# A change to a kernel

A Trainium2 kernel in Tile for eight cores. Each change is traced through the code before it is run; then its result is given, and at the end why.

## The inputs

From the reference program:

~~~python
D_MODEL = 1024
BATCH = 1
SEQ = 128
DEPTH = 1
DEC_BATCH = 1
DEC_SEQ = 512
PAST_LEN = 256
GRID_W = 64
D_ATTN = D_MODEL // 2
HEAD_DIM = 64
N_HEADS_A = D_ATTN // HEAD_DIM
WIN_ROWS = 8
WIN_COLS = 16
D_POOL = D_MODEL // 4
POOL_WINDOWS = (2, 4, 8, 16)
POOL_GROUP_DIM = D_POOL // len(POOL_WINDOWS)
D_CONV = D_MODEL // 4
CONV_WIDTH = 31
D_MIX = D_ATTN + D_POOL + D_CONV
D_IN = 3 * D_ATTN + D_POOL + 2 * D_CONV
N_EXPERTS = 16
N_GROUPS = 4
EXPERTS_PER_GROUP = N_EXPERTS // N_GROUPS
TOP_K = 2
D_FF = 512
EPS = 1e-6
kernel_name = "hybrid_natten_pool_conformer_moe_diffusion_step"
_drawn_inputs = setup_float32
def setup_float32(seed: int = 0) -> dict:
    key = jax.random.key(0)
    ks = jax.random.split(key, 32)
    def nrm(k, shape, s):
        return jax.random.normal(k, shape, jnp.float32) * s
    return {
        "x_prompt": nrm(ks[0], (BATCH, SEQ, D_MODEL), 1.0),
        "x_sample": nrm(ks[1], (DEC_BATCH, DEC_SEQ, D_MODEL), 1.0),
        "cache_k": nrm(ks[2], (DEC_BATCH, DEPTH, PAST_LEN, N_HEADS_A, HEAD_DIM), 1.0),
        "cache_v": nrm(ks[3], (DEC_BATCH, DEPTH, PAST_LEN, N_HEADS_A, HEAD_DIM), 1.0),
        "c": nrm(ks[4], (DEC_BATCH, D_MODEL), 1.0),
        "c_ctx": nrm(ks[5], (D_MODEL,), 1.0),
        "w_ada": nrm(ks[6], (DEPTH, D_MODEL, 6 * D_MODEL), 0.5 * D_MODEL ** -0.5),
        "b_ada": nrm(ks[7], (DEPTH, 6 * D_MODEL), 0.02),
        "norm1_g": 1.0 + nrm(ks[8], (DEPTH, D_MODEL), 0.1),
        "norm2_g": 1.0 + nrm(ks[9], (DEPTH, D_MODEL), 0.1),
        "w_in": nrm(ks[10], (DEPTH, D_MODEL, D_IN), D_MODEL ** -0.5),
        "w_out": nrm(ks[11], (DEPTH, D_MIX, D_MODEL), D_MIX ** -0.5),
        "rpb": nrm(ks[12], (DEPTH, N_HEADS_A, 2 * WIN_ROWS - 1, 2 * WIN_COLS - 1), 0.1),
        "pool_w": nrm(ks[13], (DEPTH, len(POOL_WINDOWS), POOL_GROUP_DIM, POOL_GROUP_DIM), POOL_GROUP_DIM ** -0.5),
        "pool_scale": 1.0 + nrm(ks[14], (DEPTH, D_POOL), 0.1),
        "conv_w": nrm(ks[15], (DEPTH, CONV_WIDTH, D_CONV), CONV_WIDTH ** -0.5),
        "conv_b": nrm(ks[16], (DEPTH, D_CONV), 0.02),
        "conv_ln_g": 1.0 + nrm(ks[17], (DEPTH, D_CONV), 0.1),
        "conv_ln_b": nrm(ks[18], (DEPTH, D_CONV), 0.02),
        "conv_pw_w": nrm(ks[19], (DEPTH, D_CONV, D_CONV), D_CONV ** -0.5),
        "conv_pw_b": nrm(ks[20], (DEPTH, D_CONV), 0.02),
        "w_router": nrm(ks[21], (D_MODEL, N_EXPERTS), D_MODEL ** -0.5),
        "b_router": nrm(ks[22], (N_EXPERTS,), 0.01),
        "moe_w_gate": nrm(ks[23], (DEPTH, N_EXPERTS, D_MODEL, D_FF), D_MODEL ** -0.5),
        "moe_w_up": nrm(ks[24], (DEPTH, N_EXPERTS, D_MODEL, D_FF), D_MODEL ** -0.5),
        "moe_w_down": nrm(ks[25], (DEPTH, N_EXPERTS, D_FF, D_MODEL), D_FF ** -0.5),
        "final_g": 1.0 + nrm(ks[26], (D_MODEL,), 0.1),
    }
def setup_float32(seed=0):
    import zlib
    import numpy as np
    out = dict(_drawn_inputs(seed))
    spreads = {}
    factors = {'cache_k': 3.01,
     'rpb': 8.0,
     'pool_scale': 2.688,
     'conv_b': 6.061,
     'conv_ln_g': 2.879,
     'conv_ln_b': 6.258,
     'conv_pw_b': 8.0}
    for name, (base, spread) in spreads.items():
        noise = np.random.default_rng([zlib.crc32(name.encode()), seed]).standard_normal(out[name].shape)
        drawn = base * np.exp(spread * noise) if base else spread * noise
        out[name] = __import__('jax').numpy.asarray(drawn.astype(out[name].dtype))
    for name, factor in factors.items():
        out[name] = (out[name] * factor).astype(out[name].dtype)
    return out
def setup_inputs():
    return {k: jnp.asarray(v).astype(jnp.bfloat16) for k, v in setup_float32(0).items()}
~~~

## The kernel

This version passes the check below. Parts that the changes do not touch are left out, as marked.

~~~python
import ml_dtypes
import numpy as np
from concourse import bass, mybir
from concourse.libnrt import PhysicalAddress, get_dma_mask_from_physical, logical_to_physical_core_id
BF = mybir.dt.bfloat16
F32 = mybir.dt.float32
A = mybir.AluOpType
ACTF = mybir.ActivationFunctionType
AX = mybir.AxisListType
EPS = 1e-6
NEG = -1e30
NB = 32
CAP = NB
GRP = [list(range(8))]
ALL8 = ("core_a", "core_b", "hbm")
KS = (0, 64, 192, 256)
VOFF = (0, 128, 64, 192, 320, 256, 384)
VIDX = ((0, 1), (2, 3), (3, 4), (5, 6))
def input_shard_spec():
    return {
        "x_prompt": (None, ALL8, None),
        "x_sample": (None, ALL8, None),
# ... lines 23 to 34 left out
def _tables():
# ... lines 36 to 54 left out
    four = np.tile(np.eye(32), (4, 4))
# ... lines 56 to 65 left out
        def full(n):
            m = np.zeros((n, n), np.float32)
            for t in range(n):
                lo = min(max(t - win // 2, 0), n - 1)
                hi = min(max(t + win - win // 2 - 1, 0), n - 1)
                m[lo : hi + 1, t] = 1.0 / (hi - lo + 1)
                m[t, t] -= 1.0
            return m
# ... lines 74 to 81 left out
def kernel(tc, ins, outs):
    nc = tc.nc
    V, S, P, T = nc.vector, nc.scalar, nc.gpsimd, nc.tensor
# ... lines 85 to 90 left out
    rp_d = nc.dram_tensor("rp_scratch", [8, 64, 8], BF)
    g2_d = nc.dram_tensor("g2_scratch", [2, 1024], F32)
# ... lines 93 to 99 left out
    ):
        def ps(name="ps", dt=F32, shape=None):
            return pp.tile(shape or [128, 512], dt, name=name, tag="ps")
        def bcast(ap, shape):
            return ap.broadcast_to(shape)
        def load(out, in_, after=None, eng=None):
            d = (eng or nc.sync).dma_start(out=out, in_=in_)
            if after is not None:
                tc.add_manual_dep(d.ins, after.ins.name, mybir.DependencyInfo(mybir.DependencyClass.Sync, mybir.DependencyReason.DATA), reason="load order")
            return d
        def flag_after(_, name):
            f = cp.tile([1, 8], F32, name=name)
            return P.memset(f[:], 0.0)
        S_pre = cp.tile([128, 1], F32, name="S_pre")
        V.memset(S_pre[:], 0.0)
        ccol = ap_.tile([128, 2], BF, name="ccol")
# ... lines 116 to 118 left out
        xt = ap_.tile([80, 1024], BF, name="xt")
        load(xt[0:64, :], ins["x_sample"][0])
        load(xt[64:80, :], ins["x_prompt"][0])
        wad1 = ap_.tile([128, 2048], BF, name="wad1", tag="F")
        load(wad1[:], ins["w_ada"][0, :, 0:2048])
        idb = cp.tile([128, 128], BF, name="idb")
        load(idb[:], id_d[:, :], eng=nc.gpsimd)
        rpb_s = ap_.tile([15, 31], BF, name="rpb_s")
        load(rpb_s[:], ins["rpb"][0, 0], eng=nc.gpsimd)
        zer = ap_.tile([17, 8, 8], BF, name="zer")
        P.memset(zer[:], 0.0)
        vr2 = ap_.tile([16, 128], BF, name="vr2")
        load(vr2[0:8, :], ins["norm2_g"][0].rearrange("(j p) -> j p", p=128), eng=nc.gpsimd)
        for i, n in enumerate(("conv_ln_g", "conv_ln_b")):
            src = ins[n][0].rearrange("(R q p) -> q R p", R=8, q=2)
            load(vr2[8 + 2 * i : 10 + 2 * i, :].rearrange("q (R p) -> q R p", R=8), src, eng=nc.gpsimd)
        load(vr2[12:14, :], ins["pool_scale"][0].rearrange("(j p) -> j p", p=128), eng=nc.gpsimd)
        load(vr2[14:16, :], ins["conv_pw_b"][0].rearrange("(j p) -> j p", p=128), eng=nc.gpsimd)
        pid = nc.sync.partition_id()
        wi = ap_.tile([128, 8, 288], BF, name="wi", tag="wi")
        w_in = ins["w_in"][0].rearrange("(k p) c -> p k c", p=128)
        def load_wi(o, n, base, stride, after=None):
            load(wi[:, :, o : o + n], w_in[:, :, bass.ds(pid * stride + base, n)], after)
        for a in ((0, 64, 0, 64), (64, 32, 1792, 32), (96, 32, 2048, 32)):
            load_wi(*a)
        load(rp_d[:, 0:16, :].rearrange("r d s -> d r s"), zer[0:16])
        load(rp_d[:, 47:64, :].rearrange("r d s -> d r s"), zer[:])
        vrow = ap_.tile([56, 128], BF, name="vrow")
        load(vrow[0:48, :], ins["b_ada"][0].rearrange("(j p) -> j p", p=128), eng=nc.scalar)
        load(vrow[48:56, :], ins["norm1_g"][0].rearrange("(j p) -> j p", p=128), eng=nc.scalar)
        ones = cp.tile([128, 128], BF, name="ones")
        V.memset(ones[:], 1.0)
        wrm = cp.tile([128, 512], BF, name="wrm")
        V.memset(wrm[:], 0.5)
        o256 = cp.tile([128, 128], BF, name="o256")
        V.memset(o256[:], 1.0 / 256)
        nhalf = cp.tile([128, 1], F32, name="nhalf")
        P.memset(nhalf[:], -0.5)
        cwb = ap_.tile([128, 8, 32], BF, name="cwb")
        P.memset(cwb[:], 0.0)
        def warm(n):
            w = ps("pwm")
            for i in range(n):
                T.matmul(w[:], lhsT=wrm[:, 0:128], rhs=wrm[:], start=i == 0, stop=i == n - 1)
        def exchange(*sends):
            outs_ = [s[0] for s in sends if not callable(s)]
            with tc.collective(replica_groups=GRP, shared_outs=outs_, sems=len(outs_)) as cc:
                sems, waits = iter(cc.sems), []
                for s in sends:
                    if callable(s):
                        s()
                        continue
                    out, in_, kw = s
                    recv = next(sems)
                    waits.append((recv, cc.remote_dma_broadcast_einops(out, in_, remote_sem=recv, **kw), out))
                for recv, inc, out in waits:
                    cc.wait_inc(recv, inc, acquire=[out])
        GATHER = dict(repeat="R p f -> S p R f")
        CHAN = dict(rearrange="R (q p) S f -> S (R p) q f", sizes={"p": 16})
        I32 = mybir.dt.int32
        def half_rstd_of(parts, name):
            r = ap_.tile([80, 1], F32, name=name)
            V.tensor_scalar(r[:], parts[0], parts[1] if len(parts) == 2 else 0.0, 4 * EPS, op0=A.add, op1=A.add)
            y = ap_.tile([80, 1], F32, name=name + "y")
            P.tensor_tensor(y[:], r[:], nhalf[0:80], op=A.pow)
            return y
        ss = ap_.tile([80, 2], F32, name="ss")
        junk = ap_.tile([80, 2, 512], BF, name="junk", tag="H")
        th = ap_.tile([128, 2], F32, name="th")
# ... lines 188 to 190 left out
        scT = ap_.tile([128, 2], BF, name="scT")
# ... lines 192 to 194 left out
        xn = ap_.tile([80, 1024], BF, name="xn")
# ... lines 196 to 206 left out
        rpT = ap_.tile([31, 15], BF, name="rpT")
        S.copy(rpT[:], prt[:])
        mp1 = ap_.tile([128, 32], F32, name="mp1")
        S.copy(mp1[:], pm1[:].rearrange("p j c -> p (j c)"))
        xnT = ap_.tile([128, 640], BF, name="xnT")
        V.tensor_copy(xnT[:, 0:320], pts[0][:].rearrange("p k t -> p (k t)"))
        S.copy(xnT[:, 320:640], pts[1][:].rearrange("p k t -> p (k t)"))
        xg = ap_.tile([128, 8, 640], BF, name="xg", tag="B")
        mg1 = ap_.tile([128, 8, 32], F32, name="mg1")
        go1 = flag_after(exchange((mg1[:], mp1[:], GATHER), (xg[:], xnT[:], GATHER)), "go1")
        vec = ap_.tile([128, 56], F32, name="vec")
# ... lines 218 to 220 left out
        bias = ap_.tile([128, 3, 256], BF, name="bias")
        def load_bias(r, eng):
            load(bias[r::8], bass.AP(rp_d, (7 - r) * 512 + 128, [[8, 16], [-64, 3], [1, 256]]), eng=eng)
# ... lines 224 to 226 left out
        tab = cp.tile([128, tab_np.shape[1]], BF, name="tab")
        load(tab[:], tab_d[:, :], go1)
        ck = ap_.tile([128, 2, 64], BF, name="ck")
        load(ck[:], ins["cache_k"][0, 0, :, 0, :].rearrange("(t p) d -> p t d", p=128), go1)
        cv = ap_.tile([128, 2, 64], BF, name="cv")
# ... lines 232 to 240 left out
        cb = ap_.tile([32, 1], BF, name="cb")
# ... lines 242 to 244 left out
        pww = ap_.tile([128, 2, 256], BF, name="pww")
# ... lines 246 to 248 left out
        plw = ap_.tile([64, 4, 64], BF, name="plw")
        load(plw[:], ins["pool_w"][0].rearrange("g c o -> c g o"), eng=nc.gpsimd)
        band = cp.tile([128, 528], BF, name="band")
        load(band[:], band_d[bass.ds(pid // 2, 1), :, :].squeeze(0), go1)
        wad2 = ap_.tile([128, 4096], BF, name="wad2", tag="E")
# ... lines 254 to 256 left out
        wcp = ap_.tile([128, 4, 1024], BF, name="wcp", tag="G")
        load(wcp[:], w_out[512:1024, :].rearrange("(t p) f -> p t f", p=128), go1)
        yb = ap_.tile([128, 704], BF, name="yb")
        P.memset(yb[:], 0.0)
        pbd = ap_.tile([128, 2, 2, 64], BF, name="pbd")
        P.memset(pbd[:], 0.0)
        st = ap_.tile([128, 2, 5, 128], BF, name="st")
        P.memset(st[:], 0.0)
        seg = ap_.tile([128, 2, 5], F32, name="seg")
# ... lines 266 to 270 left out
        pxt = ps("pxt", BF, [128, 8, 80])
# ... lines 272 to 274 left out
        ve2 = ap_.tile([128, 16], F32, name="ve2")
        V.tensor_scalar(ve2[:, 0:8], pv2[:, 0:8], 2.0, None, op0=A.mult)
        V.tensor_copy(ve2[:, 8:16], pv2[:, 8:16])
        xT = ap_.tile([128, 8, 80], BF, name="xT")
        S.copy(xT[:], pxt[:])
        pwbb = ap_.tile([128, 2], BF, name="pwbb")
        V.tensor_copy(pwbb[:], ve2[:, 14:16])
        m1 = ap_.tile([128, 16, 2], F32, name="m1")
        V.tensor_reduce(m1[:].rearrange("p j c -> p (j c)"), mg1[:].rearrange("p R f -> p f R"), axis=AX.X, op=A.add)
        V.tensor_tensor(m1[:], m1[:], bcast(vec[:, 0:16].unsqueeze(2), [128, 16, 2]), op=A.add)
        a1 = ap_.tile([128, 8, 2], F32, name="a1")
        V.scalar_tensor_tensor(a1[:], m1[:, 8:16, :], 1.0, bcast(vec[:, 48:56].unsqueeze(2), [128, 8, 2]), op0=A.add, op1=A.mult)
        hT = ap_.tile([128, 8, 640], BF, name="hT", tag="A")
# ... lines 288 to 291 left out
        def project(lhsT_of, m):
            zs = ps("zs", F32, [128, 512])
            zp = ps("zp", F32, [128, 128])
            for k in range(8):
                T.matmul(zs[0:m, :], lhsT=lhsT_of(k), rhs=hT[:, k, 0:512], start=k == 0, stop=k == 7)
                T.matmul(zp[0:m, :], lhsT=lhsT_of(k), rhs=hT[:, k, 512:640], start=k == 0, stop=k == 7)
            return zs, zp
        qT = ap_.tile([64, 640], BF, name="qT")
        kv = ap_.tile([128, 640], BF, name="kv")
        uT = ap_.tile([128, 640], BF, name="uT")
        def cr(ap):
            return ap.rearrange("p (r c) -> p c r", r=8)
# ... lines 304 to 306 left out
        tg = ap_.tile([96, 640], BF, name="tg")
        S.activation(tg[64:96, 0:512], zs[96:128, :], ACTF.Tanh, scale=0.5)
        S.activation(tg[64:96, 512:640], zp[96:128, :], ACTF.Tanh, scale=0.5)
        yt = ap_.tile([96, 640], BF, name="yt")
# ... lines 311 to 313 left out
        cdg = ap_.tile([128, 8, 32], BF, name="cdg")
        P.tensor_tensor(cdg[:], cwb[:], bcast(cmask_t.unsqueeze(1), [128, 8, 32]), op=A.mult)
        cbf = ap_.tile([32, 1], F32, name="cbf")
        P.tensor_copy(cbf[:], cb[:])
        def shifted(e, g):
            sl = slice(32 * g, 32 * g + 32)
            e(yb[sl, 15 - g : 527 - g], yt[64:96, 0:512])
            e(yb[sl, 559 - g : 687 - g], yt[64:96, 512:640])
# ... lines 322 to 331 left out
        ckT = ap_.tile([64, 256], BF, name="ckT")
        S.copy(ckT[:], pck[:])
        scs, pes, pTs, rss = {}, {}, {}, {}
        def scores(b):
            sc = scs[b] = ps("sc", F32, [128, 512])
            if b < 4:
                q = qT[:, 128 * b : 128 * b + 128]
                T.matmul(sc[:, 256:512], lhsT=q, rhs=ckT[:], start=True, stop=True)
                T.matmul(sc[:, 0:256], lhsT=flip_t, rhs=bias[:, (0, 1, 1, 2)[b], :], start=True, stop=False)
                T.matmul(sc[:, 0:256], lhsT=q, rhs=kv[0:64, KS[b] : KS[b] + 256], start=False, stop=True)
            else:
                T.matmul(sc[:, 0:128], lhsT=qT[:, 512:640], rhs=kv[0:64, 512:640], start=True, stop=True)
        def row_max(b):
            n = 512 if b < 4 else 128
            nm = ap_.tile([128, 1], F32, name=f"nm{b}")
            V.tensor_reduce(nm[:], scs[b][:, 0:n], axis=AX.X, op=A.max, negate=True)
            pes[b] = ap_.tile([128, n], BF, name=f"pe{b}")
            rss[b] = ap_.tile([128, 1], F32, name=f"rs{b}")
            S.activation(pes[b][:, 0:n], scs[b][:, 0:n], ACTF.Exp, bias=nm[:], scale=1.0, accum_out=rss[b][:])
        def scaled(b):
            n = 512 if b < 4 else 128
            V.reciprocal(rss[b][:], rss[b][:])
            V.tensor_scalar(pes[b][:, 0:n], pes[b][:, 0:n], rss[b][:], None, op0=A.mult)
        def turned(b):
            nt = 4 if b < 4 else 1
            ptr = ps("ptr", BF, [128, 4, 128])
            for i in range(nt):
                T.transpose(ptr[:, i, :], pes[b][:, 128 * i : 128 * i + 128], idb[:])
            pTs[b] = rp.tile([128, 4, 128], BF, name="pT")
            S.copy(pTs[b][:, 0:nt, :], ptr[:, 0:nt, :])
        aT = ap_.tile([96, 8, 80], BF, name="aT")
        def attended(b):
            nt = 4 if b < 4 else 1
            po = ps("po", F32, [64, 128])
            vs = [vt[:, VIDX[b][0], :], vt[:, VIDX[b][1], :], cv[:, 0, :], cv[:, 1, :]] if b < 4 else [vt[:, 7, :]]
            for i in range(nt):
                T.matmul(po[:], lhsT=vs[i], rhs=pTs[b][:, i, :], start=i == 0, stop=i == nt - 1)
            if b < 4:
                V.tensor_copy(aT[0:64, :, 16 * b : 16 * b + 16], po[:].rearrange("p (c r) -> p r c", r=8))
            else:
                V.tensor_copy(aT[0:64, :, 64:80], po[:].rearrange("p (r t) -> p r t", r=8))
# ... lines 373 to 389 left out
        vt = ap_.tile([128, 8, 64], BF, name="vt")
# ... lines 391 to 400 left out
        pwT = ap_.tile([128, 2, 2, 128], BF, name="pwT")
# ... lines 402 to 413 left out
        cvT = ap_.tile([32, 8, 80], BF, name="cvT")
# ... lines 415 to 424 left out
        mp2 = ap_.tile([128, 64], F32, name="mp2")
        mg2 = ap_.tile([128, 8, 64], F32, name="mg2")
# ... lines 427 to 429 left out
        cvr = ap_.tile([128, 2, 80], BF, name="cvr")
        go1b = flag_after(exchange((cvr[:], cvT[:], CHAN), (mg2[:], mp2[:], GATHER)), "go1b")
        wrb = ap_.tile([128, 8, 16], BF, name="wrb")
        load(wrb[:], ins["w_router"].rearrange("(k p) e -> p k e", p=128), go1b)
        idf = cp.tile([128, 128], F32, name="idf")
        load(idf[:], idf_d[:, :], go1b)
        wo = ap_.tile([128, 8, 1024], BF, name="wo", tag="D")
# ... lines 437 to 439 left out
        br = ap_.tile([80, 16], BF, name="br")
        load(br[:], ins["b_router"].unsqueeze(0).broadcast_to([80, 16]), go1b)
        fg = ap_.tile([128, 256], BF, name="fg")
        wg = wp.tile([128, 2, 8, 512], BF, name="wg")
        wu = wp.tile([128, 2, 8, 512], BF, name="wu")
        wd = wp.tile([128, 2, 4, 1024], BF, name="wd")
# ... lines 446 to 450 left out
        ut = ap_.tile([128, 5, 32], BF, name="ut")
# ... lines 452 to 457 left out
        plT = ap_.tile([128, 2, 64], BF, name="plT")
# ... lines 459 to 481 left out
        dv = ap_.tile([128, 2, 80], F32, name="dv")
        V.tensor_tensor(dv[:], cvr[:], bcast(pmu[:].unsqueeze(1), [128, 2, 80]), op=A.subtract)
        dsq = ap_.tile([128, 2, 80], BF, name="dsq")
# ... lines 485 to 489 left out
        rv = ap_.tile([128, 80], F32, name="rv")
        ry = ap_.tile([128, 80], F32, name="ry")
        rt = ap_.tile([128, 80], F32, name="rt")
# ... lines 493 to 519 left out
        atr = ap_.tile([128, 6, 80], BF, name="atr")
# ... lines 521 to 524 left out
        def conv_fold(q, h, copy):
            pw = ps("pw")
            for o in range(2):
                T.matmul(pw[:], lhsT=pwT[:, o, q, :], rhs=wcp[:, 2 + o, 512 * h : 512 * h + 512], start=o == 0, stop=o == 1)
            copy(wo[:, 4 + q, 512 * h : 512 * h + 512], pw[:])
        def pool_fold(q, h, copy):
            pw = ps("pw")
            for t in range(2):
                T.matmul(pw[64 * t : 64 * t + 64, :], lhsT=pbd[:, t, q, :], rhs=wcp[:, t, 512 * h : 512 * h + 512], start=True, stop=True)
            copy(wo[:, 6 + q, 512 * h : 512 * h + 512], pw[:])
# ... lines 535 to 545 left out
        cst = ap_.tile([128, 8], F32, name="cst")
        m2s = ap_.tile([128, 32, 2], F32, name="m2s")
        m2 = ap_.tile([128, 32, 5], F32, name="m2")
# ... lines 549 to 557 left out
        for _ in nxt:
            pass
        tv = ap_.tile([128, 2, 80], F32, name="tv")
        S.activation(tv[:], dv[:], ACTF.Tanh, scale=0.5)
        pool_fold(1, 1, V.tensor_copy)
        cy = ap_.tile([128, 2, 80], BF, name="cy")
        V.scalar_tensor_tensor(cy[:], tv[:], 1.0, dv[:], op0=A.add, op1=A.mult)
        b2f = ap_.tile([128, 8, 80], F32, name="b2f", tag="C")
        def five(a):
            return a.rearrange("p (a b) -> p a b", b=16)
        def wide(a):
            return bcast(a.unsqueeze(2), [128, 5, 16])
        wrf = ap_.tile([128, 8, 16], F32, name="wrf")
        P.tensor_copy(wrf[:], wrb[:])
        P.tensor_copy(b2f[:].rearrange("p k (a b) -> p k a b", b=16), bcast(m2[:, 8:16, :].unsqueeze(3), [128, 8, 5, 16]))
        b2t = ap_.tile([80, 1024], F32, name="b2t", tag="b2t")
        g2r = ap_.tile([2, 1024], F32, name="g2r", tag="E")
        g2p = ap_.tile([128, 2, 256], F32, name="g2p")
        x1p = ap_.tile([128, 3, 256], F32, name="x1p")
        def to_rows(src, dst):
            for hh in range(2):
                px = ps("px", F32, [80, 512])
                for kk in range(4):
                    T.transpose(px[:, 128 * kk : 128 * kk + 128], src[:, 4 * hh + kk, :], idf[:])
                S.copy(dst[:, 512 * hh : 512 * hh + 512], px[:])
        pl_ = ps("pl", F32, [16, 2, 80])
        lgT = ap_.tile([16, 2, 80], F32, name="lgT")
        plt = ps("plt", F32, [80, 2, 16])
        bw = ap_.tile([80, 16], F32, name="bw")
        rhs_tiles = [(q, atr[:, q, :]) for q in range(4)] + [(6, atr[:, 4, :]), (7, atr[:, 5, :]), (4, cy[:, 0, :]), (5, cy[:, 1, :])]
        u2 = ap_.tile([128, 8, 80], F32, name="u2", tag="u2")
        x1 = ap_.tile([128, 8, 80], F32, name="x1")
        xsq = ap_.tile([128, 8, 80], BF, name="xsq")
        pn = ps("pn", F32, [80, 1])
        for hh in range(4):
            py = ps("py", F32, [128, 2, 80])
            for kk in range(2):
                k = 2 * hh + kk
                for i, (t, r) in enumerate(rhs_tiles):
                    if hh == 0 and kk == 0 and i == 6:
                        to_rows(b2f, b2t)
                    T.matmul(py[:, kk, :], lhsT=wo[:, t, 128 * k : 128 * k + 128], rhs=r, start=i == 0, stop=i == 7)
            ks = slice(2 * hh, 2 * hh + 2)
# ... lines 601 to 629 left out
        h2ts = [ap_.tile([80, 512], BF, name=f"h2t{h}") for h in range(2)]
        h2g = ap_.tile([128, 2, 5, 512], BF, name="h2g", tag="B")
        h2u = ap_.tile([80, 512], F32, name="h2u", tag="H")
        gw = ap_.tile([80, 16], F32, name="gw")
        gg = ap_.tile([128, 5, 2], F32, name="gg")
        ROWS = dict(repeat="R (q p) f -> S (R p) q f", sizes={"p": 16})
        V.scalar_tensor_tensor(h2ts[0][:], ph[0][:], r2[:], b2t[:, 0:512], op0=A.mult, op1=A.add)
        def gates():
            lg = ap_.tile([80, 16], F32, name="lg")
            V.scalar_tensor_tensor(lg[:], plt[:, 0, :], r2[:], bw[:], op0=A.mult, op1=A.add)
            aff = ap_.tile([80, 16], F32, name="aff")
# ... lines 641 to 645 left out
            sel = ap_.tile([80, 4, 2, 4], F32, name="sel")
            V.tensor_tensor(sel[:], bcast(aff[:].rearrange("p (g e) -> p g e", g=4).unsqueeze(2), [80, 4, 2, 4]), bcast(br[:].rearrange("p (g e) -> p g e", g=4).unsqueeze(2), [80, 4, 2, 4]), op=A.add)
            pairs = ap_.tile([80, 4, 2, 4], F32, name="pairs")
# ... lines 649 to 651 left out
            gsc = ap_.tile([80, 4], F32, name="gsc")
            V.tensor_reduce(gsc[:], pairs[:].rearrange("p g a b -> p g (a b)"), axis=AX.X, op=A.max)
            gm = ap_.tile([80, 1], F32, name="gm")
            V.tensor_reduce(gm[:], gsc[:], axis=AX.X, op=A.max)
            V.tensor_scalar(gsc[:], gsc[:], gm[:], 1.0, op0=A.is_ge, op1=A.subtract)
            msel = ap_.tile([80, 4, 4], F32, name="msel")
            V.scalar_tensor_tensor(msel[:], bcast(gsc[:].unsqueeze(2), [80, 4, 4]), 1e30, sel[:, :, 0, :], op0=A.mult, op1=A.add)
            top = ap_.tile([80, 8], F32, name="top")
            ms = msel[:].rearrange("p g e -> p (g e)")
            V.max(top[:], ms)
            gsum = ap_.tile([80, 1], F32, name="gsum")
# ... lines 663 to 671 left out
        TG = (0, 32, 48)
        for g in range(3):
            px = ps("px", F32, [128, 256])
# ... lines 675 to 687 left out
        mk = ap_.tile([128, 5, 2], BF, name="mk")
# ... lines 689 to 693 left out
        rk = ap_.tile([128, 5, 2], F32, name="rk")
        V.scalar_tensor_tensor(rk[:], mk[:], -256.0, pos[:, 0], op0=A.mult, op1=A.add)
        oh = ap_.tile([128, 5, 2, 2, NB], BF, name="oh")
        og = ap_.tile([128, 5, 2, 2, NB], BF, name="og")
        it5, im5 = (bcast(t.unsqueeze(1), [128, 10, NB]).rearrange("p (q e) c -> p q e c", e=2) for t in (iota_t, iotam_t))
        ex = ap_.tile([128, 2, 5], F32, name="ex")
        xc = ap_.tile([128, 2, 5], F32, name="xc")
# ... lines 701 to 704 left out
        ov = ap_.tile([128, 5, 2], F32, name="ov")
        om = ap_.tile([128, 5, 2], F32, name="om")
# ... lines 707 to 711 left out
        left = ap_.tile([1, 1], F32, name="left")
        lefti = ap_.tile([1, 1], I32, name="lefti")
        V.tensor_scalar(left[:], xc[0:1, 0, 4:5], xc[0:1, 1, 4:5], -float(CAP), op0=A.max, op1=A.add)
        V.tensor_scalar(lefti[:], left[:], 0.0, None, op0=A.max)
        gh = ap_.tile([128, 5, 2], F32, name="gh")
# ... lines 717 to 719 left out
        xe = ap_.tile([128, 8, 6, 2, NB], BF, name="xe", tag="G")
        pxs = {}
        for ks_ in (range(6), range(6, 8)):
            for k in ks_:
                px = pxs[k] = ps("pxe", F32, [128, 6, 2, NB])
# ... lines 725 to 727 left out
            for k in ks_:
                px = pxs[k]
                for q in range(5):
                    w = h2g[:, k // 4, q, 128 * (k % 4) : 128 * (k % 4) + 128]
                    T.matmul(px[:, 5], lhsT=w, rhs=oh[:, q, 1], start=q == 0, stop=q == 4)
                if k % 2:
                    V.tensor_copy(xe[:, k], px[:])
                else:
                    S.copy(xe[:, k], px[:])
        nleft = nc.values_load(lefti[:], min_val=0, max_val=640)
        kvc = ap_.tile([128, 130], BF, name="kvc")
        kvg = ap_.tile([128, 8, 130], BF, name="kvg")
        pkc = ps("pkc", BF, [128, 64])
        T.transpose(pkc[:], kv[0:64, 512:640], idb[0:64, 0:64])
        S.copy(kvc[:, 0:64], pkc[:])
        P.tensor_copy(kvc[:, 64:128], vt[:, 7, :])
        P.memset(kvc[:, 128:130], 0.0)
        P.tensor_scalar(kvc[0:1, 128:129], left[:], 0.0, None, op0=A.max)
        exchange((kvg[:], kvc[:], GATHER))
        fing = ap_.tile([128, 3, 8, 256], BF, name="fing", tag="D")
        P.memset(fing[:].bitcast(F32), 0.0)
        four = cp.tile([128, 128], F32, name="four")
        V.tensor_scalar(four[:], four_t, 0.25, None, op0=A.mult)
        nc.sync.dma_start(out=outs[2][0, 0, :, :, :], in_=kvg[:, :, 0:64])
        nc.sync.dma_start(out=outs[3][0, 0, :, :, :], in_=kvg[:, :, 64:128])
        hid = ap_.tile([128, 4, 6, 2, NB], BF, name="hid")
        for e in range(2):
            for f in range(4):
                pgu = ps("pgu", F32, [128, 2, 6, NB])
                for i, w in enumerate((wg, wu)):
                    for k in range(8):
                        T.matmul(pgu[:, i], lhsT=w[:, e, k, 128 * f : 128 * f + 128], rhs=xe[:, k, :, e, :], start=k == 0, stop=k == 7)
                tt = rp.tile([128, 6, NB], F32, name="tt")
                S.activation(tt[:], pgu[:, 0], ACTF.Tanh, scale=0.5)
                V.scalar_tensor_tensor(tt[:], tt[:], 1.0, pgu[:, 0], op0=A.add, op1=A.mult)
                V.tensor_tensor(hid[:, f, :, e, :], tt[:], pgu[:, 1], op=A.mult)
                if (e, f) == (1, 0):
                    anyi = ap_.tile([1, 1], I32, name="anyi")
                    V.tensor_reduce(anyi[:], kvg[0:1, :, 128], axis=AX.X, op=A.max)
        anyleft = nc.values_load(anyi[:], min_val=0, max_val=640)
        pst = ps("pst", BF, [128, 5, 128])
# ... lines 769 to 779 left out
        ye = ap_.tile([128, 3, 1024], BF, name="ye", tag="E")
        yy = ap_.tile([128, 5, 1024], BF, name="yy", tag="A")
        def down(t, h, copy):
            pd = ps("pd")
            for f in range(4):
                for j in range(2):
                    for e in range(2):
                        ro = 64 * j + 32 * e
                        T.matmul(pd[ro : ro + 32, :], lhsT=hid[:, f, 2 * t + j, e, :], rhs=wd[:, e, f, 512 * h : 512 * h + 512], start=f == 0, stop=f == 3)
            copy(ye[:, t, 512 * h : 512 * h + 512], pd[:])
        def scatter(q, h, copy):
            pz = ps("pz")
            hs = slice(512 * h, 512 * h + 512)
            if q < 4:
                T.matmul(pz[:], lhsT=st[:, 0, q, :], rhs=ye[:, q // 2, hs], start=True, stop=False)
            T.matmul(pz[:], lhsT=st[:, 1, q, :], rhs=ye[:, 2, hs], start=q == 4, stop=True)
            copy(yy[:, q, hs], pz[:])
# ... lines 797 to 813 left out
        QG = ((0, 1), (2, 3), (4,))
        yr = [ap_.tile([128, len(q), 1024], BF, name=f"yr{g}", tag=("C", "F", "yr2")[g]) for g, q in enumerate(QG)]
        TOK = dict(rearrange="R (S p) q f -> S (R p) q f", sizes={"p": 16})
        exchange(*((yr[g][:, :, c], yy[:, QG[g][0] : QG[g][-1] + 1, c], TOK) for g, c in ((0, slice(0, 1024)), (2, slice(0, 1024)), (1, slice(0, 512)), (1, slice(512, 1024)))))
        def gather_rows(g, src):
            qs = QG[g]
            pc = ps("pc", F32, [128, 256])
            for q in qs:
                e = 1 if g == 2 else q % 2
                for j in range(4):
                    T.matmul(pc[32 * j : 32 * j + 32, :], lhsT=sel_t[:, 32 * e : 32 * e + 32], rhs=src[:, q - qs[0], 256 * j : 256 * j + 256], start=q == qs[0], stop=q == qs[-1])
            return pc
        yx = [ap_.tile([128, len(q), 1024], BF, name=f"yx{g}", tag=("wi", "b2t", "u2")[g]) for g, q in enumerate(QG)]
        with tc.If(anyleft > 0):
            for y in yx:
                V.memset(y[:], 0.0)
            with tc.For_i(0, (nleft + (2 * CAP - 1)) // (2 * CAP), 1):
                V.tensor_scalar(ov[:], ov[:], -float(CAP), None, op0=A.add)
                for j in range(2):
                    V.tensor_tensor(oh[:, :, j], it5, bcast(ov[:].unsqueeze(3), [128, 5, 2, NB]), op=A.is_equal)
                    V.tensor_tensor(og[:, :, j], oh[:, :, j], bcast(gh[:].unsqueeze(3), [128, 5, 2, NB]), op=A.mult)
                    if j == 0:
                        V.tensor_scalar(ov[:], ov[:], -float(CAP), None, op0=A.add)
                for k in range(8):
                    px = ps("pxe", F32, [128, 2, 2, NB])
                    for q in range(5):
                        T.matmul(px[:], lhsT=h2g[:, k // 4, q, 128 * (k % 4) : 128 * (k % 4) + 128], rhs=oh[:, q], start=q == 0, stop=q == 4)
                    V.tensor_copy(xe[:, k, 0:2], px[:])
                for e in range(2):
                    for f in range(4):
                        pgu = ps("pgu", F32, [128, 2, 2, NB])
                        for i, w in enumerate((wg, wu)):
                            for k in range(8):
                                T.matmul(pgu[:, i], lhsT=w[:, e, k, 128 * f : 128 * f + 128], rhs=xe[:, k, 0:2, e, :], start=k == 0, stop=k == 7)
                        tt = rp.tile([128, 6, NB], F32, name="tt")
                        S.activation(tt[:, 0:2], pgu[:, 0], ACTF.Tanh, scale=0.5)
                        V.scalar_tensor_tensor(tt[:, 0:2], tt[:, 0:2], 1.0, pgu[:, 0], op0=A.add, op1=A.mult)
                        V.tensor_tensor(hid[:, f, 0:2, e, :], tt[:, 0:2], pgu[:, 1], op=A.mult)
                pst = ps("pst", BF, [128, 5, 128])
                for q in range(5):
                    T.transpose(pst[:, q, :], og[:, q].rearrange("p j e c -> p (j e c)"), idb[:])
                V.tensor_copy(st[:, 0], pst[:])
                for h in range(2):
                    hs = slice(512 * h, 512 * h + 512)
                    pd = ps("pd")
                    for f in range(4):
                        for j in range(2):
                            for e in range(2):
                                ro = 64 * j + 32 * e
                                T.matmul(pd[ro : ro + 32, :], lhsT=hid[:, f, j, e, :], rhs=wd[:, e, f, hs], start=f == 0, stop=f == 3)
                    S.copy(ye[:, 0, hs], pd[:])
                    for q in range(5):
                        pz = ps("pz")
                        T.matmul(pz[:], lhsT=st[:, 0, q, :], rhs=ye[:, 0, hs], start=True, stop=True)
                        V.tensor_tensor(yx[q // 2][:, q % 2, hs], yx[q // 2][:, q % 2, hs], pz[:], op=A.add)
            rx = [fing[:, g].rearrange("p (q R) c -> p q (R c)", q=2) for g in range(3)]
            exchange(*((rx[g][:, 0 : len(q)], yx[g][:], TOK) for g, q in enumerate(QG)))
            for g in range(3):
                pc = gather_rows(g, rx[g])
                pt_ = rp.tile([128, 256], F32, name="pt_")
                V.tensor_tensor(pt_[:], pc[:], g2p[:, g // 2], op=A.mult)
                V.tensor_tensor(x1p[:, g], x1p[:, g], pt_[:], op=A.add)
        x2 = ap_.tile([128, 3, 256], F32, name="x2", tag="G")
        sf = ap_.tile([128, 3], F32, name="sf")
        junk = ap_.tile([128, 3, 256], BF, name="junk2", tag="H")
        fin = ap_.tile([128, 3, 256], BF, name="fin")
        rf = ap_.tile([128, 3], F32, name="rf")
        rfy = ap_.tile([128, 3], F32, name="rfy")
        def combine(g):
            pc = gather_rows(g, yr[g])
            V.tensor_tensor(x2[:, g], pc[:], g2p[:, g // 2], op=A.mult)
            V.tensor_tensor(x2[:, g], x2[:, g], x1p[:, g], op=A.add)
            S.activation(junk[:, g], x2[:, g], ACTF.Square, scale=1.0 / 16, accum_out=sf[:, g : g + 1])
        def rstd(g):
            pf = ps("pf", F32, [128, 1])
            T.matmul(pf[:], lhsT=four[:], rhs=sf[:, g : g + 1], start=True, stop=True)
            S.activation(rf[:, g : g + 1], pf[:], ACTF.Copy, bias=EPS)
            P.tensor_tensor(rfy[:, g : g + 1], rf[:, g : g + 1], nhalf[:], op=A.pow)
        def finish(g):
            V.scalar_tensor_tensor(fin[:, g], x2[:, g], rfy[:, g : g + 1], fg[:], op0=A.mult, op1=A.mult)
        combine(0)
        combine(2)
        with tc.collective(replica_groups=GRP, shared_outs=[fing[:, g] for g in range(3)], sems=3) as cc:
            sems = list(cc.sems)
            def send(*gs):
                for arm in tc.SwitchCoreId([mybir.EngineType.Pool]):
                    rank = arm.logical % 8
                    chip = [logical_to_physical_core_id(arm.logical - rank + r, arm.node_id_4) for r in range(8)]
                    masks = [get_dma_mask_from_physical(p, chip[0]) for p in chip]
                    to = PhysicalAddress.from_phys(chip[0], node_id=arm.node_id_4)
                    for g in gs:
                        cc.remote_dma(fing[:, g, rank, :], fin[:, g], remote_sem=sems[g], pid=to.pnc, routing_id=to.rid, dma_engine_mask=masks[rank])
                    if rank == 0 and gs[-1] == 1:
                        for w in range(3):
                            cc.wait_inc(sems[w], sum(m.bit_count() for m in masks), acquire=[fing[:, w]])
            rstd(0)
            rstd(2)
            combine(1)
            finish(0)
            finish(2)
# ... lines 914 to 927 left out
~~~

## The check

Each version is built for the chip and then run in the instruction-level simulator with its race detector on. The run must end, and the outputs must be finite and agree with the reference within bounds. A version can fail by a data race, a semaphore race, a deadlock, NaN or inf, wrong values, a read of memory that it has not written, or a refusal by the build. The simulator fills memory that was never written with NaN and refuses most reads of bytes that still belong to an earlier tile. Tile gives a tile its slot at its first write; tiles of one tag take their slots in the order in which the code first writes them, while other ready work may be reordered; a deadlock over slots is found when the kernel is built.

## Change 1, to the kernel above

~~~diff
--- before.py
+++ after.py
@@ -814,7 +814,6 @@
         QG = ((0, 1), (2, 3), (4,))
         yr = [ap_.tile([128, len(q), 1024], BF, name=f"yr{g}", tag=("C", "F", "yr2")[g]) for g, q in enumerate(QG)]
         TOK = dict(rearrange="R (S p) q f -> S (R p) q f", sizes={"p": 16})
-        exchange(*((yr[g][:, :, c], yy[:, QG[g][0] : QG[g][-1] + 1, c], TOK) for g, c in ((0, slice(0, 1024)), (2, slice(0, 1024)), (1, slice(0, 512)), (1, slice(512, 1024)))))
         def gather_rows(g, src):
             qs = QG[g]
             pc = ps("pc", F32, [128, 256])
@@ -823,56 +822,6 @@
                 for j in range(4):
                     T.matmul(pc[32 * j : 32 * j + 32, :], lhsT=sel_t[:, 32 * e : 32 * e + 32], rhs=src[:, q - qs[0], 256 * j : 256 * j + 256], start=q == qs[0], stop=q == qs[-1])
             return pc
-        yx = [ap_.tile([128, len(q), 1024], BF, name=f"yx{g}", tag=("wi", "b2t", "u2")[g]) for g, q in enumerate(QG)]
-        with tc.If(anyleft > 0):
-            for y in yx:
-                V.memset(y[:], 0.0)
-            with tc.For_i(0, (nleft + (2 * CAP - 1)) // (2 * CAP), 1):
-                V.tensor_scalar(ov[:], ov[:], -float(CAP), None, op0=A.add)
-                for j in range(2):
-                    V.tensor_tensor(oh[:, :, j], it5, bcast(ov[:].unsqueeze(3), [128, 5, 2, NB]), op=A.is_equal)
-                    V.tensor_tensor(og[:, :, j], oh[:, :, j], bcast(gh[:].unsqueeze(3), [128, 5, 2, NB]), op=A.mult)
-                    if j == 0:
-                        V.tensor_scalar(ov[:], ov[:], -float(CAP), None, op0=A.add)
-                for k in range(8):
-                    px = ps("pxe", F32, [128, 2, 2, NB])
-                    for q in range(5):
-                        T.matmul(px[:], lhsT=h2g[:, k // 4, q, 128 * (k % 4) : 128 * (k % 4) + 128], rhs=oh[:, q], start=q == 0, stop=q == 4)
-                    V.tensor_copy(xe[:, k, 0:2], px[:])
-                for e in range(2):
-                    for f in range(4):
-                        pgu = ps("pgu", F32, [128, 2, 2, NB])
-                        for i, w in enumerate((wg, wu)):
-                            for k in range(8):
-                                T.matmul(pgu[:, i], lhsT=w[:, e, k, 128 * f : 128 * f + 128], rhs=xe[:, k, 0:2, e, :], start=k == 0, stop=k == 7)
-                        tt = rp.tile([128, 6, NB], F32, name="tt")
-                        S.activation(tt[:, 0:2], pgu[:, 0], ACTF.Tanh, scale=0.5)
-                        V.scalar_tensor_tensor(tt[:, 0:2], tt[:, 0:2], 1.0, pgu[:, 0], op0=A.add, op1=A.mult)
-                        V.tensor_tensor(hid[:, f, 0:2, e, :], tt[:, 0:2], pgu[:, 1], op=A.mult)
-                pst = ps("pst", BF, [128, 5, 128])
-                for q in range(5):
-                    T.transpose(pst[:, q, :], og[:, q].rearrange("p j e c -> p (j e c)"), idb[:])
-                V.tensor_copy(st[:, 0], pst[:])
-                for h in range(2):
-                    hs = slice(512 * h, 512 * h + 512)
-                    pd = ps("pd")
-                    for f in range(4):
-                        for j in range(2):
-                            for e in range(2):
-                                ro = 64 * j + 32 * e
-                                T.matmul(pd[ro : ro + 32, :], lhsT=hid[:, f, j, e, :], rhs=wd[:, e, f, hs], start=f == 0, stop=f == 3)
-                    S.copy(ye[:, 0, hs], pd[:])
-                    for q in range(5):
-                        pz = ps("pz")
-                        T.matmul(pz[:], lhsT=st[:, 0, q, :], rhs=ye[:, 0, hs], start=True, stop=True)
-                        V.tensor_tensor(yx[q // 2][:, q % 2, hs], yx[q // 2][:, q % 2, hs], pz[:], op=A.add)
-            rx = [fing[:, g].rearrange("p (q R) c -> p q (R c)", q=2) for g in range(3)]
-            exchange(*((rx[g][:, 0 : len(q)], yx[g][:], TOK) for g, q in enumerate(QG)))
-            for g in range(3):
-                pc = gather_rows(g, rx[g])
-                pt_ = rp.tile([128, 256], F32, name="pt_")
-                V.tensor_tensor(pt_[:], pc[:], g2p[:, g // 2], op=A.mult)
-                V.tensor_tensor(x1p[:, g], x1p[:, g], pt_[:], op=A.add)
         x2 = ap_.tile([128, 3, 256], F32, name="x2", tag="G")
         sf = ap_.tile([128, 3], F32, name="sf")
         junk = ap_.tile([128, 3, 256], BF, name="junk2", tag="H")
@@ -891,10 +840,72 @@
             P.tensor_tensor(rfy[:, g : g + 1], rf[:, g : g + 1], nhalf[:], op=A.pow)
         def finish(g):
             V.scalar_tensor_tensor(fin[:, g], x2[:, g], rfy[:, g : g + 1], fg[:], op0=A.mult, op1=A.mult)
-        combine(0)
-        combine(2)
-        with tc.collective(replica_groups=GRP, shared_outs=[fing[:, g] for g in range(3)], sems=3) as cc:
+        yx = ap_.tile([128, 5, 1024], BF, name="yx", tag="YX")
+        rx = ap_.tile([128, 5, 1024], BF, name="rx", tag="RX")
+        parts = [(yr[g][:, :, c], yy[:, QG[g][0] : QG[g][-1] + 1, c]) for g, c in ((0, slice(0, 1024)), (2, slice(0, 1024)), (1, slice(0, 512)), (1, slice(512, 1024)))]
+        with tc.collective(replica_groups=GRP, shared_outs=[p[0] for p in parts] + [rx[:]] + [fing[:, g] for g in range(3)], sems=8) as cc:
             sems = list(cc.sems)
+            incs = [cc.remote_dma_broadcast_einops(o, i, remote_sem=sm, **TOK) for sm, (o, i) in zip(sems, parts)]
+            for sm, inc, (o, i) in zip(sems, incs, parts):
+                cc.wait_inc(sm, inc, acquire=[o])
+            with tc.If(anyleft > 0):
+                V.memset(yx[:], 0.0)
+                ohr, ogr = (t[:].rearrange("p q j e c -> p q (j e c)") for t in (oh, og))
+                ohs, ogs = (t.rearrange("p q (e j c) -> p q j e c", e=2, j=2) for t in (ohr, ogr))
+                xer = xe[:].rearrange("p k a e c -> p k (a e c)")
+                hidr = hid[:].rearrange("p f a e c -> p f (a e c)")
+                with tc.For_i(0, (nleft + (2 * CAP - 1)) // (2 * CAP), 1):
+                    V.tensor_scalar(ov[:], ov[:], -float(CAP), None, op0=A.add)
+                    for j in range(2):
+                        V.tensor_tensor(ohs[:, :, j], it5, bcast(ov[:].unsqueeze(3), [128, 5, 2, NB]), op=A.is_equal)
+                        V.tensor_tensor(ogs[:, :, j], ohs[:, :, j], bcast(gh[:].unsqueeze(3), [128, 5, 2, NB]), op=A.mult)
+                        if j == 0:
+                            V.tensor_scalar(ov[:], ov[:], -float(CAP), None, op0=A.add)
+                    for h in range(2):
+                        px = ps("pxr")
+                        for q in range(5):
+                            T.matmul(px[:], lhsT=ohr[:, q], rhs=h2g[:, h, q, :], start=q == 0, stop=q == 4)
+                        V.tensor_copy(ye[:, 1, 512 * h : 512 * h + 512], px[:])
+                    pxt = ps("pxt", BF, [128, 8, 128])
+                    for k in range(8):
+                        T.transpose(pxt[:, k, :], ye[:, 1, 128 * k : 128 * k + 128], idb[:])
+                    V.tensor_copy(xer[:, :, 0:128], pxt[:])
+                    pgu = [ps("pgr") for _ in range(2)]
+                    for p, w in zip(pgu, (wg, wu)):
+                        for e in range(2):
+                            for k in range(8):
+                                T.matmul(p[64 * e : 64 * e + 64, :], lhsT=xer[:, k, 64 * e : 64 * e + 64], rhs=w[:, e, k, :], start=k == 0, stop=k == 7)
+                    tt = ap_.tile([128, 512], F32, name="ttr", tag="H")
+                    S.activation(tt[:], pgu[0][:], ACTF.Tanh, scale=0.5)
+                    V.scalar_tensor_tensor(tt[:], tt[:], 1.0, pgu[0][:], op0=A.add, op1=A.mult)
+                    V.tensor_tensor(ye[:, 2, 0:512], tt[:], pgu[1][:], op=A.mult)
+                    pht = ps("pht", BF, [128, 4, 128])
+                    for f in range(4):
+                        T.transpose(pht[:, f, :], ye[:, 2, 128 * f : 128 * f + 128], idb[:])
+                    V.tensor_copy(hidr[:, :, 0:128], pht[:])
+                    pst = ps("pst", BF, [128, 5, 128])
+                    for q in range(5):
+                        T.transpose(pst[:, q, :], ogr[:, q], idb[:])
+                    V.tensor_copy(st[:, 0], pst[:])
+                    for h in range(2):
+                        hs = slice(512 * h, 512 * h + 512)
+                        pd = ps("pd")
+                        for e in range(2):
+                            for f in range(4):
+                                T.matmul(pd[64 * e : 64 * e + 64, :], lhsT=hidr[:, f, 64 * e : 64 * e + 64], rhs=wd[:, e, f, hs], start=f == 0, stop=f == 3)
+                        S.copy(ye[:, 0, hs], pd[:])
+                        for q in range(5):
+                            pz = ps("pz")
+                            T.matmul(pz[:], lhsT=st[:, 0, q, :], rhs=ye[:, 0, hs], start=True, stop=True)
+                            V.tensor_tensor(yx[:, q, hs], yx[:, q, hs], pz[:], op=A.add)
+                cc.wait_inc(sems[4], cc.remote_dma_broadcast_einops(rx[:], yx[:], remote_sem=sems[4], **TOK), acquire=[rx[:]])
+                for g in range(3):
+                    pc = gather_rows(g, rx[:, QG[g][0] : QG[g][-1] + 1])
+                    pt_ = rp.tile([128, 256], F32, name="pt_")
+                    V.tensor_tensor(pt_[:], pc[:], g2p[:, g // 2], op=A.mult)
+                    V.tensor_tensor(x1p[:, g], x1p[:, g], pt_[:], op=A.add)
+            combine(0)
+            combine(2)
             def send(*gs):
                 for arm in tc.SwitchCoreId([mybir.EngineType.Pool]):
                     rank = arm.logical % 8
@@ -902,10 +913,10 @@
                     masks = [get_dma_mask_from_physical(p, chip[0]) for p in chip]
                     to = PhysicalAddress.from_phys(chip[0], node_id=arm.node_id_4)
                     for g in gs:
-                        cc.remote_dma(fing[:, g, rank, :], fin[:, g], remote_sem=sems[g], pid=to.pnc, routing_id=to.rid, dma_engine_mask=masks[rank])
+                        cc.remote_dma(fing[:, g, rank, :], fin[:, g], remote_sem=sems[5 + g], pid=to.pnc, routing_id=to.rid, dma_engine_mask=masks[rank])
                     if rank == 0 and gs[-1] == 1:
                         for w in range(3):
-                            cc.wait_inc(sems[w], sum(m.bit_count() for m in masks), acquire=[fing[:, w]])
+                            cc.wait_inc(sems[5 + w], sum(m.bit_count() for m in masks), acquire=[fing[:, w]])
             rstd(0)
             rstd(2)
             combine(1)
~~~

### Trace

1. The diff by hunk.
 - Hunk 1 removes the `exchange(*((yr[g][:, :, c], ...` call, which had its own collective with four semaphores.
 - Hunk 2 removes the three `yx` tiles (tags `wi`, `b2t`, `u2`), the old overflow `If`/`For_i`, the `rx` views over `fing`, and the second exchange.
 - Hunk 3 adds `yx` (tag `YX`) and `rx` (tag `RX`), both `[128, 5, 1024]` BF. It opens one collective with `sems=8` that covers the four yr parts, `rx` and three `fing` slices. It adds a new overflow loop with PSUM names `pxr`, `pxt`, `pgr`, `pht`, `pst`, `pd`, `pz` (all tag `ps`) and `ttr` (tag `H`). `combine(0)` and `combine(2)` move inside the collective.
 - Hunk 4 changes `sems[g]` and `sems[w]` to `sems[5 + g]` and `sems[5 + w]`.

2. Semaphore indices. `zip(sems, parts)` uses 0 to 3, the overflow send uses 4, and the final sends use 5, 6, 7. That makes eight distinct ones, matching `sems=8`. `shared_outs` has 4 + 1 + 3 = 8 entries. Each of 0 to 3 is waited once, with the `inc` returned by its own send. Semaphore 4 is sent and waited inside the same `If`. Could cores disagree on taking that `If`? `anyi` is the max over `kvg[0:1, :, 128]`, which holds all eight cores' counts, so all eight take the same arm. No mismatch here.

3. Waits removed with the old blocks. The yr waits return as `cc.wait_inc(sm, inc, acquire=[o])`, ahead of `combine` and the `If`. The three old overflow waits become the single wait on `sems[4]` with `acquire=[rx[:]]`, ahead of `gather_rows(g, rx[...])`. Nothing read afterwards has lost its wait.

4. `fing` is now announced as ready earlier. Its local writers before that are `P.memset(fing[:].bitcast(F32), 0.0)` and, in the same slot `D`, the earlier `wo`. The old overflow views `rx` over `fing` are gone, so nothing local uses `fing` between the announcement and the final sends. This is cleaner than before.

5. Layout inside the loop. `oh` is `[128, 5, 2, 2, 32]`, flattened to 128 columns and re-split as `(e j c)`, so column = 64e + 32j + c. `ohs[:, :, j]` has shape `[128, 5, 2, 32]`, the shape of `it5`. The gather matmul `lhsT=ohr[:, q]`, `rhs=h2g[:, h, q, :]` gives `[128 slots, 512]`, stored at `ye[:, 1, 512h...]`. For k = 0, 3, 7 the transposes read columns 0, 384, 896 and fill `pxt[:, k, :]`, so `xer[:, k, 64e + ...]` holds expert e's slots. `ogr` transposed carries the same slot order into `st[:, 0]`, and `pd[64 * e : 64 * e + 64]` follows it. The order is consistent from end to end.

6. PSUM. `pxt` is 8 × 128 × 2 = 2048 bytes, one bank. `pxr`, `pgr` and `pd` are 512 fp32, one bank. In `pgr`, the e = 0 group starts and ends on partitions 0 to 63, then e = 1 on 64 to 127. The Trainium skill's PSUM page clears written-bits by bank and quadrant, and these quadrants are disjoint. `V.scalar_tensor_tensor(tt[:], tt[:], 1.0, pgu[0][:]` has one PSUM input, and the other vector operations have at most one. Legal.

7. Reuse of `ye[:, 1]` and `ye[:, 2]` as scratch. The main `scatter` reads them first, and those matmuls come before in the code, so the write-after-read is tracked. All 128 partitions and all the columns read are written each trip: `ye[:, 2, 0:512]` before `f` = 0..3, `hidr[:, :, 0:128]` before `pd`. On the last trip `yx[:, q, hs]` has been memset and accumulated. No unwritten read appears.

8. Slot `H`. `ttr` is 512 × 4 = 2048 bytes, the size of `h2u` and of the first `junk` (2 × 512 × 2). `junk2` is first written in `combine`, after the `If`, so the code order of first writes is h2u, ttr, junk2. This tag neither grows nor forms a cycle.

9. Space. `YX` and `RX` are new tags of 10240 bytes each, so the growth is 20480 bytes. The tags the old `yx` borrowed remain: `wi` still holds the tile of 4608, `b2t` 4096, `u2` 2560. Nothing shrinks. Does 20 KiB fit? Printed tiles are summed in bytes per partition, rounded up to 32 and taking the maximum per tag, on the assumption of one slot per tag.
 - Lettered tags: A 10240, B 10240, C 4096 (yr0), D 16384, E 8192, F 4096, G 8192, H 2048; subtotal 63488.
 - `wi` 4608, `b2t` 4096, `u2` 2560, `yr2` 2048; subtotal 13312, running 76800.
 - `wg`, `wu`, `wd`: 16384 each, 49152; running 125952.
 - `xt` 2048, `xn` 2048, `xnT` 1280, `mg1` 1024, `bias` 1536, `pww` 1024, `yb` 1408, `st` 2560, `xT` 1280; 14208; running 140160.
 - `qT`, `kv`, `uT`, `tg`, `yt` 6400, `pe0..4` 4352, `aT` 1280, `vt` 1024, `pwT` 1024, `cvT` 1280, `mg2` 2048; 17408; running 157568.
 - `g2p` 2048, `x1p` 3072, `x1` 2560, `xsq` 1280, `h2t0/1` 2048, `oh` and `og` 2560, `hid` 3072, `kvg` 2080, `fin` 1536; 20256; running 177824.
 - Middle sizes: `zer` 128, `vr2` 256, `vrow` 256, `cwb` 512, `mp1` 128, `vec` 224, `ck` and `cv` 512, `plw` 512, `pbd` 512, `m1` 128, `cdg` 512, `ckT` 512, `mp2` 256, `cvr` 320, `wrb` 256, `fg` 512, `ut` 320, `plT` 256, `dv` 640, `dsq` 320, `rv`, `ry`, `rt` 960, `atr` 960, `m2s` 256, `m2` 640, `tv` 640, `cy` 320, `wrf` 512, `lgT` 640, `kvc` 288; 12288; running 190112.
 - Small tiles (`nm`, `rs`, `sel`, `pairs`, `gg`, `ex` and the like): about 1900; running about 192000.
 - `cp`: `idb`, `ones`, `o256` 768, `wrm` 1024, `band` 1056, `idf` and `four` 1024, a few words; about 4000 plus `tab`; running about 196000.
 - `rp` with a single slot: `pT` 1024, `tt` 768, `pt_` 1024, 2816; running about 198800.

10. The limit. The Trainium skill's SBUF page gives 224 KiB per partition, about 208 KiB usable after the 16 KiB descriptor scratch. The kernel issues plain DMAs from GpSimd, whose descriptors use that scratch. The old version stands at about 198800 plus `tab`, further `rp` slots and tiles on omitted lines, so it fits with at most about 14 KB free. The new version needs at least 198800 + 20480 = 219280 bytes, about 6300 above the limit of about 208 KiB. `tab`, which holds several tables including a 128-column `four_t`, only adds to that. The margin exceeds the rounding of the small tiles.

11. What could rescue it? Each tag keeps its own slot while its pool is open, and no printed line closes `ap_` before this code; the opening of the pools is on omitted lines. A scratch smaller than 16 KiB would raise the limit toward 229376, where the total could fit; no printed line sets that.

12. Weighing. The loop arithmetic, semaphore assignment and layouts hold. The one fault is the two fresh 10 KiB tags on a nearly full SBUF, met at slot allocation before anything runs. The forecast is a refusal by the build for lack of space, with the scratch size as the remaining doubt.

Verdict before the run: the build refuses it (chance of passing: 27 in 100).

### Result

The version was refused by the build.

~~~text
ValueError: Not enough space for pool "act" with 159.96875 kb per partition, max_allocated=0 in MemoryType.SB. There was 153.3125 kb per partition left
Pool allocated at kernel.py:96
~~~

## Trying a fix

Steps 9 and 12 found it: tags `YX` and `RX` add 20 kb, so pool `act` asks 159.96875 kb against 153.3125, 6.65625 too many. Since pool `rp` may still need room, the repair reuses slots: `yx` after `yy`, `rx` split over `wi`, `b2t`, `u2`.

~~~diff
--- before.py
+++ after.py
@@ -841,8 +841,8 @@
         def finish(g):
             V.scalar_tensor_tensor(fin[:, g], x2[:, g], rfy[:, g : g + 1], fg[:], op0=A.mult, op1=A.mult)
-        yx = ap_.tile([128, 5, 1024], BF, name="yx", tag="YX")
-        rx = ap_.tile([128, 5, 1024], BF, name="rx", tag="RX")
+        yx = ap_.tile([128, 5, 1024], BF, name="yx", tag="A")
+        rx = [ap_.tile([128, len(q), 1024], BF, name=f"rx{g}", tag=("wi", "b2t", "u2")[g]) for g, q in enumerate(QG)]
         parts = [(yr[g][:, :, c], yy[:, QG[g][0] : QG[g][-1] + 1, c]) for g, c in ((0, slice(0, 1024)), (2, slice(0, 1024)), (1, slice(0, 512)), (1, slice(512, 1024)))]
-        with tc.collective(replica_groups=GRP, shared_outs=[p[0] for p in parts] + [rx[:]] + [fing[:, g] for g in range(3)], sems=8) as cc:
+        with tc.collective(replica_groups=GRP, shared_outs=[p[0] for p in parts] + [r[:] for r in rx] + [fing[:, g] for g in range(3)], sems=8) as cc:
             sems = list(cc.sems)
             incs = [cc.remote_dma_broadcast_einops(o, i, remote_sem=sm, **TOK) for sm, (o, i) in zip(sems, parts)]
@@ -899,7 +899,8 @@
                             T.matmul(pz[:], lhsT=st[:, 0, q, :], rhs=ye[:, 0, hs], start=True, stop=True)
                             V.tensor_tensor(yx[:, q, hs], yx[:, q, hs], pz[:], op=A.add)
-                cc.wait_inc(sems[4], cc.remote_dma_broadcast_einops(rx[:], yx[:], remote_sem=sems[4], **TOK), acquire=[rx[:]])
+                rincs = [cc.remote_dma_broadcast_einops(rx[g][:], yx[:, q[0] : q[-1] + 1], remote_sem=sems[4], **TOK) for g, q in enumerate(QG)]
+                cc.wait_inc(sems[4], sum(rincs), acquire=[r[:] for r in rx])
                 for g in range(3):
-                    pc = gather_rows(g, rx[:, QG[g][0] : QG[g][-1] + 1])
+                    pc = gather_rows(g, rx[g])
                     pt_ = rp.tile([128, 256], F32, name="pt_")
                     V.tensor_tensor(pt_[:], pc[:], g2p[:, g // 2], op=A.mult)
~~~

Both new tags vanish and no reused slot grows by its printed sizes, so `act` should need 139.96875 kb. Three sends share `sems[4]`, but one wait takes their whole sum, so no partial count releases a buffer. The new risks are `yx` overwriting the slot of `yy`, whose sends must first finish reading, and a fault in the unrun collective around the `If`. The space argument is strong; the later stages keep the odds moderate. Chance of passing: 62 in 100.

The patched version was refused by the build.

~~~text
(Matmult: I-1023)Source Kernel "test_kernel:timed_kernel"File "kernel.py",line 677 [INTERNAL_ERROR] [NCC_IBIR151] PSUM partition on transpose matrix multiplication outputs must be 0, got partition 32 instead! - Please open a support ticket at https:/issues/new. You may also be able to obtain more information using the 'XLA_IR_DEBUG' and 'XLA_HLO_DEBUG' environment variables.
~~~

### A second try, on top of the first

The pool fits now, so the first cause held, and another refusal shows. NCC_IBIR151 names Matmult I-1023 at line 677: a transposing matmul whose PSUM output starts at partition 32, not 0. That line is left out, inside the `TG` loop that begins with `px = ps("px", F32, [128, 256])`; neither the change nor the first patch edits it, and why the unchanged version passed with it is not shown. It is likely a float32 transpose of `x1` into one 32-partition strip of `px`, for `x1p`. This repair is to supply the same values without transpose mode. A plain matmul against the same identity does, and `gather_rows` already writes such strips at `32 * j`. Only printed lines may change, so `T` is replaced around that loop.

~~~diff
--- before.py
+++ after.py
@@ -670,4 +670,15 @@
                 S.copy(g2r[:, 512 * hh : 512 * hh + 512], pg[:])
         trig = exchange((h2g[:, 0], h2ts[0][:], ROWS), gates, (gg[:], gw[:], dict(rearrange="R (q p) (S e) -> S (R p) q e", sizes={"p": 16, "e": 2})), (h2g[:, 1], h2ts[1][:], ROWS))
+        class StripT:
+            @staticmethod
+            def matmul(out, *a, **kw):
+                kw.pop("is_transpose", None)
+                return nc.tensor.matmul(out, *a, **kw)
+            @staticmethod
+            def transpose(out, in_, identity):
+                if in_.dtype != F32:
+                    return nc.tensor.transpose(out, in_, identity)
+                return nc.tensor.matmul(out, lhsT=in_, rhs=identity, start=True, stop=True)
+        T = StripT
         TG = (0, 32, 48)
         for g in range(3):
@@ -686,4 +697,5 @@
             load(fg[32 * j : 32 * j + 32, :], ins["final_g"][256 * j : 256 * j + 256].unsqueeze(0).broadcast_to([32, 256]), go3)
             load(g2p[32 * j : 32 * j + 32], g2_d[:, 256 * j : 256 * j + 256].unsqueeze(0).broadcast_to([32, 2, 256]))
+        T = nc.tensor
         mk = ap_.tile([128, 5, 2], BF, name="mk")
         V.tensor_scalar(mk[:], gg[:], 0.0, None, op0=A.is_gt)
~~~

If the left-out line is a float32 transpose issued through `T`, it becomes an ordinary matmul, for which an output at partition 32 is already used elsewhere. Each output starts and stops by itself, so clearing written-bits in its quadrant loses no data. The doubts are large: the line's form is inferred, another left-out line may hold the same form, and the collective around the `If` has not run yet. Failure is somewhat likelier than success. Chance of passing: 36 in 100.

The patched version passed the check.

The pass confirms that the borrowed slots fit and that no refusal remains; the patched version was not run on a chip. It cures the space fault. `StripT` rests on a guess at left-out lines, and the run does not show why the version before passed with them. "The same values" is unproven, since outputs are compared within bounds. Given up are transpose mode in the `TG` loop, one overflow send instead of three, and an overlap: `yx` waits for the sends of `yy`.

## Why change 1 failed

The deciding rule is from the language's tile pools: tiles of one tag share slots sized to the largest, and a new tag adds its own. The limit is the message's. The version before kept its three `yx` tiles in the tags `wi`, `b2t` and `u2` and took `rx` as views of `fing`, so `yx` and `rx` cost no new tag.

The second refusal gives its own rule: the PSUM output of the transposing matmul that it names must start at partition 0. A plain matmul may start at another strip, as in `gather_rows`. The line it names is left out and belongs to no hunk of the change, and the version before passed the check with it. So the runs do not show that the change brought this refusal about. They show only that it was absent once `T` was replaced around the `TG` loop.

On a chip. The build refuses this version, so no program exists and nothing reaches a chip.

The trace in hindsight. The forecast of a refusal for lack of space was right, and step 9 decided it: the growth "is 20480 bytes" and "Nothing shrinks", both of which recount exactly. Step 10's "about 6300" compares with 6816 bytes over, though its total rests on an estimate for small tiles and on omitted lines. Step 7 leans on `scatter` calls that are not printed. Step 11's doubt is settled by the first refusal. The trace did not foresee the refusal at line 677, which lies outside the diff. The loop arithmetic of step 5 and the disjoint PSUM quadrants of step 6 stand unaltered in the patched version, which passed; the semaphore of step 2 then served three sends, and the pass does not show whether the overflow arm was taken.

To carry over. When a change gives tiles new tags in place of borrowed ones, add the new slots to the pool's total and check whether the old tags shrink at all, since a tag keeps the size of its largest remaining tile.
